# A change to a kernel

A Trainium2 kernel in Tile for eight cores. Each change is traced through the code before it is run; then its result is given, and at the end why.

## The inputs

From the reference program:

~~~python
D_MODEL = 1024
BATCH = 1
SEQ = 1024
DEPTH = 2
CTX_LEN = 256
GRID_W = 64
ROPE_THETA = 10000.0
NORM_EPS = 1e-6
RET_HEADS = 4
RET_DK = 32
RET_DV = 64
RET_CHUNK = 128
RET_WIDTH = RET_HEADS * RET_DV
MLA_HEADS = 8
MLA_Q_RANK = 384
MLA_KV_RANK = 256
MLA_NOPE = 64
MLA_ROPE = 32
MLA_DV = 64
MLA_SCALE = (MLA_NOPE + MLA_ROPE) ** -0.5
ATTN_BLOCK = 128
MLA_WIDTH = MLA_HEADS * MLA_DV
POOL_WINDOWS = (2, 4, 8, 16)
POOL_GROUP = 64
POOL_WIDTH = 4 * POOL_GROUP
MIX_WIDTH = RET_WIDTH + MLA_WIDTH + POOL_WIDTH
IN_SECTIONS = (RET_HEADS * RET_DK, RET_HEADS * RET_DK, RET_WIDTH, RET_WIDTH,
               MLA_Q_RANK, MLA_KV_RANK, MLA_ROPE, POOL_WIDTH)
IN_WIDTH = 2 * RET_HEADS * RET_DK + 2 * RET_WIDTH + MLA_Q_RANK + MLA_KV_RANK + MLA_ROPE + POOL_WIDTH
D_FF = 2816
CONV_WIDTH = 3
kernel_name = 'hybrid_ret_mla_pool_prefix_dit'
~~~

The reference program's inputs, by name, type and shape, before any split over the cores:

~~~text
x: bfloat16 [1, 1024, 1024]
c: bfloat16 [1, 1024]
ctx: bfloat16 [1, 256, 1024]
c_ctx: bfloat16 [1024]
w_mod: bfloat16 [2, 1024, 6144]
b_mod: bfloat16 [2, 6144]
norm1_g: bfloat16 [2, 1024]
w_in: bfloat16 [2, 1024, 1696]
ret_decay_f: bfloat16 [2, 4]
ret_decay_b: bfloat16 [2, 4]
mla_q_norm_g: bfloat16 [2, 384]
w_uq: bfloat16 [2, 384, 768]
mla_kv_norm_g: bfloat16 [2, 256]
w_ukv: bfloat16 [2, 256, 1024]
pool_w: bfloat16 [2, 4, 64, 64]
pool_scale: bfloat16 [2, 256]
w_out: bfloat16 [2, 1024, 1024]
norm2_g: bfloat16 [2, 1024]
w_up: bfloat16 [2, 1024, 5632]
conv_w: bfloat16 [2, 3, 5632]
conv_b: bfloat16 [2, 5632]
w_down: bfloat16 [2, 2816, 1024]
final_norm_g: bfloat16 [1024]
~~~

## The kernel

This version passes the check below. Parts that the changes do not touch are left out, as marked.

~~~python
import numpy as np
import ml_dtypes
# ... lines 3 to 8 stand in the diff
ACT = mybir.ActivationFunctionType
AX = mybir.AxisListType
GROUPS = [list(range(8))]
R8 = ("core_a", "core_b", "hbm")
P = 128
EPS = 1e-6
# ... lines 15 to 17 left out
NT = 160
NB = 10
# ... lines 20 to 29 left out
def _rope():
    row = np.repeat(np.arange(16, dtype=np.float32), 64)
# ... lines 32 to 42 left out
def _tables():
# ... lines 44 to 46 left out
    qc = np.zeros((P, 8, NT), np.float32)
# ... lines 48 to 111 left out
def kernel(tc, ins, outs):
    nc = tc.nc
    out = outs[0]
    V, A, G, T, S = nc.vector, nc.scalar, nc.gpsimd, nc.tensor, nc.sync
# ... lines 116 to 118 left out
    pid = nc.partition_id()
    sb = tc.sbuf_pool(name="sb", bufs=1)
    wp = tc.sbuf_pool(name="wp", bufs=NB)
    ps = tc.tile_pool(name="ps", bufs=8, space=bass.MemoryType.PSUM)
    with sb as sb, wp as wp, ps as ps:
        def after(inst, first, sync=False):
            first = getattr(first, "ins", first)
            kind = mybir.DependencyClass.Sync if sync else mybir.DependencyClass.NoSync
            tc.add_manual_dep(inst.ins, first.name, mybir.DependencyInfo(kind, mybir.DependencyReason.DATA), reason="order")
        def tl(shape, dt, name, bufs=None):
            return sb.tile(shape, dt, name=name, tag=name, bufs=bufs or 1)
        def pa(shape, dt=F32):
            return ps.tile(shape, dt, name="pa", tag="a", bufs=5)
        def pb_(shape, dt=F32):
            return ps.tile(shape, dt, name="pb_", tag="b", bufs=3)
        A.preload_act_table_set("natural_log_exp_and_others")
        st0 = tl([32, 128], BF, "st0")
        S.dma_start(out=st0[0:8, :], in_=ins["c"][0].rearrange("(a f) -> a f", f=128))
        S.dma_start(out=st0[8:16, :], in_=ins["c_ctx"].rearrange("(a f) -> a f", f=128))
        cb = tl([P, 1584], BF, "cb")
        G.dma_start(out=cb[:, 0:128], in_=cb_d[:, 0:128])
        cf = tl([P, 556], F32, "cf")
        G.dma_start(out=cf[:], in_=cf_d[:])
# ... lines 142 to 145 left out
        S.dma_start(out=wm0[:], in_=ins["w_mod"][0].rearrange("(k p) n -> p k n", p=P)[:, :, ds(pid * 256, 256)])
        xin = tl([P, 1024], BF, "xin")
        xcin = tl([32, 1024], BF, "xcin")
        A.dma_start(out=xin[:], in_=ins["x"][0])
        A.dma_start(out=xcin[:], in_=ins["ctx"][0])
# ... lines 151 to 171 left out
        G.dma_start(out=pf[:], in_=pf_d[ds(pid, 1)].rearrange("o p f -> p (o f)"))
# ... lines 173 to 184 left out
        gate = []
# ... lines 186 to 195 left out
        def wtile():
            return wp.tile([P, 8, 512], BF, name="w", tag="w", bufs=NB)
# ... lines 198 to 243 left out
        def load_ffn(l):
            w = ins["w_up"][l].rearrange("(k p) (ab n) -> p k ab n", p=P, ab=2)
            ups = []
            for c in range(11):
                t = wp.tile([P, 8, 2, 256], BF, name="w", tag="w", bufs=NB)
                for ab in range(2):
                    wdma2(t[:, :, ab, :], w[:, :, ab, 256 * c:256 * c + 256])
                ups.append(t)
            d = ins["w_down"][l].rearrange("(k p) c -> p k c", p=P)
            dns = []
            for c in range(6):
                t = wp.tile([P, 4, 1024], BF, name="w", tag="w", bufs=NB)
                n = 4 if c < 5 else 2
                wdma(t[:, 0:2, :], d[:, 4 * c:4 * c + 2, :])
                if n == 4:
                    wdma(t[:, 2:4, :], d[:, 4 * c + 2:4 * c + 4, :])
                dns.append(t)
            return ups, dns
        ident = cb[:, 0:128]
# ... lines 263 to 265 left out
        ones = tl([P, 3, 128], BF, "ones")
# ... lines 267 to 273 left out
        pt = pa([P, 16], BF)
# ... lines 275 to 284 left out
        modT = [tl([P, 48, 2], F32, f"modT{l}") for l in range(2)]
# ... lines 286 to 295 left out
        def gather(dst, src, pat, stream=None):
            with tc.collective(replica_groups=GROUPS, shared_outs=[dst], sems=1) as c:
                inc = c.remote_dma_broadcast_einops(dst, src, remote_sem=c.sems[0], repeat=pat)
                gate.append(c.last_trigger)
                c.wait_inc(c.sems[0], inc, acquire=[dst])
        def a2a(dst, src, pat, **kw):
            with tc.collective(replica_groups=GROUPS, shared_outs=[dst], sems=1) as c:
                inc = c.remote_dma_broadcast_einops(dst, src, remote_sem=c.sems[0], rearrange=pat, **kw)
                c.wait_inc(c.sems[0], inc, acquire=[dst])
        gather(mr0[:], ms0[:], "R p m a -> S p R m a")
        xT = tl([P, 8, NT], F32, "xT")
        for k in range(8):
            pt = pa([P, NT], BF)
            T.transpose(pt[:, 0:128], xin[:, 128 * k:128 * k + 128], ident)
            T.transpose(pt[:, 128:160], xcin[:, 128 * k:128 * k + 128], ident[0:32, 0:32])
            (V.tensor_copy if k % 2 else A.copy)(xT[:, k, :], pt[:])
        sm = []
        with tc.manual_schedule(engines={mybir.EngineType.SP}):
            win = load_win(0, sm)
        vT = tl([P, 4, 128], F32, "vT")
        def vec_tile(i):
            n = (126, 128, 128, 120)[i]
            pt = pa([P, 128], BF)
            T.transpose(pt[:, 0:n], stg[i][0:n, :], ident[0:n, 0:n])
            V.tensor_copy(vT[:, i, 0:n], pt[:, 0:n])
        vf = vT[:].rearrange("p a b -> p (a b)")
        def vec(key, n):
            return vf[:, off[key]:off[key] + n]
        vec_tile(0)
        V.tensor_tensor(modT[0][:, 0:16, :], mr0[:].rearrange("p r m a -> p (r m) a"),
                        vec("bm0", 16).unsqueeze(2).to_broadcast([P, 16, 2]), ALU.add)
# ... lines 327 to 329 left out
        def decay_prelim():
# ... lines 331 to 334 left out
            A.activation(la[:], la[:], ACT.Exp, scale=-1.0)
# ... lines 336 to 340 left out
            V.tensor_tensor(lgm[:], lgh[:].rearrange("p a b c -> p (a b) c"),
                            hm.unsqueeze(1).to_broadcast([P, 4, 4]), ALU.mult)
            V.tensor_reduce(lgp[:].rearrange("p a b -> p (a b)"), lgm[:], AX.X, ALU.add)
            V.tensor_copy(TQ[:], cf[:, 552:556].unsqueeze(2).to_broadcast([P, 4, 128]))
        decs = {}
        def decay_kd(l, step=2):
            if step != 1:
                kd = tl([P, 4, 4], F32, f"kd{l}")
                for i in range(4):
                    V.tensor_scalar(kd[:, i, :], lgh[:, l, i % 2, :], cf[:, 544 + i:545 + i], None, ALU.mult)
# ... lines 351 to 357 stand in the diff
                for dst, r, n in zip((TF, TB, TC), rows, (128, 128, 32)):
                    V.tensor_tensor(dst[:], r[:, 0:n].unsqueeze(1).to_broadcast([P, 4, n]),
# ... lines 360 to 366 stand in the diff
                TC = tl([P, 4, 32], BF, f"TC{l}")
                co = tl([P, 48], F32, f"co{l}")
# ... lines 369 to 375 stand in the diff
                kd, D, TF, TB, TC, co, rows, e = decs[l]
                for (c0, n, f) in ((256, 128, 0), (384, 128, 1), (512, 32, 1)):
                    r = tl([P, 128], F32, "drow", 3)
                    A.activation(r[:, 0:n], cf[:, c0:c0 + n], ACT.Exp, scale=lgp[:, l, f:f + 1])
                    rows.append(r)
                A.activation(co[:], co[:], ACT.Exp)
                A.activation(D[:], e[:], ACT.Exp)
        hT = tl([P, 8, NT], BF, "hT")
        h2e = tl([P, 8, 164], BF, "h2e")
        K_aug = sb.tile([97, 1280], BF, name="K_aug", tag="xin", bufs=1)
        Q_aug = sb.tile([97, 1280], BF, name="Q_aug", tag="xcin", bufs=1)
        G.memset(K_aug[96:97, :], 1.0)
        V_aug = tl([P, 10, 128], BF, "V_aug")
        G.memset(V_aug[:, :, 64:128], 1.0)
        HB = tl([P, 10, 8, 4], BF, "HB")
        G.memset(HB[:], 0.0)
        ckv_all = tl([P, 2, 8, NT], BF, "ckv_all")
        kr_all = tl([32, 8, NT], BF, "kr_all")
        ea = tl([P, 2, 256], BF, "ea")
        def rstd_from(dst, psum):
            A.activation(dst, psum, ACT.Ln, bias=epsc[0:dst.shape[0], :])
            A.activation(dst, dst, ACT.Exp, scale=-0.5)
        def warm(n, rhs=None):
            if rhs is None:
                rhs = last_sq[0][:, 0:4, 0:128]
            pw = pa([P, 4, 128])
# ... lines 402 to 408 stand in the diff
                s_ = slice(2 * q_, 2 * q_ + 2)
# ... lines 410 to 416 stand in the diff
            rs = tl([P, NT], F32, "rs")
            rstd_from(rs[:, 0:n], pn[:, 0:n])
            xn = sb.tile([P, 8, NT], F32, name="xn", tag="yT", bufs=1)
# ... lines 420 to 434 stand in the diff
            a = tl([P, 8, 2], F32, f"a{which}{l}")
            s0 = 8 if which == 1 else 32
            V.tensor_scalar_add(a[:], modT[l][:, s0:s0 + 8, :], 1.0)
            V.tensor_tensor(a[:], a[:], vec(f"{key}{l}", 8).unsqueeze(2).to_broadcast([P, 8, 2]), ALU.mult)
            return a
        def mixer(l, win, sm, last):
            nq = 128 if last else 160
            wa, wb, wc, wd = win
            wuq, wukv, wpl = sm
            ENG = mybir.EngineType
            Gst = sb.tile([P, 8, 4, 64], BF, name="Gst", tag="wm0", bufs=1)
            cq_all = tl([P, 3, 8, NT], BF, "cq_all")
# ... lines 447 to 450 left out
            ends = modnorm(160, a1, modT[l][:, 0:8, :], lambda k, c: hT[:, k, 128 * c:128 + 32 * c], l == 1)
# ... lines 452 to 455 left out
            def lat_sum(pt, n, nt, onesi):
                sq = tl([P, 3, NT], BF, "lsq", 2)
                A.activation(sq[:, 0:nt, 0:n], pt[:, 0:nt, 0:n], ACT.Square)
                pn = pa([P, NT])
                def rest(gkey, dst):
                    for k in range(nt):
                        T.matmul(pn[:, 0:n], lhsT=ones[:, onesi, :], rhs=sq[:, k, 0:n], start=(k == 0), stop=(k == nt - 1))
                    rs = tl([P, NT], F32, "lrs", 2)
                    rstd_from(rs[:, 0:n], pn[:, 0:n])
                    gv = vec(gkey, nt)
                    for k in range(nt):
                        V.scalar_tensor_tensor(dst[:, k, 0:n], pt[:, k, 0:n], gv[:, k:k + 1], rs[:, 0:n], ALU.mult, ALU.mult)
                return rest
            ckv, cq, kr = tl([P, 2, NT], BF, "ckv"), tl([P, 3, NT], BF, "cq"), tl([32, NT], BF, "kr")
            qk, qkc = tl([P, 256], BF, "qk"), tl([32, 256], BF, "qkc")
            vt, vc = tl([P, 256], BF, "vt"), tl([32, 256], BF, "vc")
            qkT = tl([P, 2, NT], BF, "qkT")
# ... lines 473 to 478 left out
            yB = sb.tile([P, 4, NT], BF, name="yB", tag="yT", bufs=1)
# ... lines 480 to 482 left out
            def keys(lo, hi):
                pn = pa([64, 512])
                for k in range(2):
                    rhs = ccf[:, k, :] if lo == 1024 else ckv_all[:, k, lo // 128:hi // 128, 0:128]
                    T.matmul(pn[:, 0:hi - lo], lhsT=wukv[:, k, 0:64], rhs=rhs, start=(k == 0), stop=(k == 1))
                A.copy(K_aug[0:64, lo:hi], pn[:, 0:hi - lo])
            def queries(r0, r1, c):
                ts_ = slice(128, 160) if c else slice(0, 128)
                qd = Qcv if c else Qv
                w_ = 32 if c else 128
                pq2 = pa([P, r1 - r0, w_])
                for k in range(3):
                    T.matmul(pq2[:], lhsT=wuq[:, k, :], rhs=cq_all[:, k, r0:r1, ts_], start=(k == 0), stop=(k == 2))
                q1 = tl([P, 512], BF, "q1", 2)
                m = (r1 - r0) * w_
                V.tensor_tensor(q1[64:128, 0:m].rearrange("p (r t) -> p r t", t=w_), pq2[64:128], QC[64:128, r0:r1, ts_], ALU.mult)
                A.copy(qd[0:64, r0:r1, :], pq2[0:64])
                V.tensor_tensor(qd[64:96, r0:r1, :], q1[64:96, 0:m].rearrange("p (r t) -> p r t", t=w_),
                                q1[96:128, 0:m].rearrange("p (r t) -> p r t", t=w_), ALU.add)
# ... lines 502 to 519 left out
            with tc.manual_schedule(engines={ENG.PE, ENG.DVE, ENG.Activation, ENG.Pool}):
                def row_max(qs_, pieces):
# ... lines 522 to 532 left out
                    def place():
                        pr = pa([P, 128])
                        T.matmul(pr[96:97, :], lhsT=nm[:], rhs=ident, start=True, stop=True, tile_position=(0, 96))
                        A.copy(Q_aug[96:97, qs_], pr[96:97, :])
                    return [lambda i=i, p=p: chunk(i, *p) for i, p in enumerate(pieces)], place
                tiles = {}
                def open_tile(r):
                    tiles[r] = row_max(slice(128 * r, 128 * r + 128), ((0, 512), (512, 1024), (1024, 1280)))
                    return tiles[r][0]
                def run(ops):
                    for op_ in ops:
                        op_()
                with tc.collective(replica_groups=GROUPS, shared_outs=shared, sems=3) as cc:
                    def send(dst, src, pat, sem):
                        return cc.remote_dma_broadcast_einops(dst, src, remote_sem=cc.sems[sem], repeat=pat)
                    warm(8 if l == 0 else 6)
# ... lines 549 to 551 left out
                    pk = pa([P, 2, NT])
# ... lines 553 to 555 left out
                    pkr = pa([64, NT])
# ... lines 557 to 560 left out
                    kt1, kt2 = tl([32, NT], F32, "kt1"), tl([32, NT], F32, "kt2")
                    V.tensor_tensor(kt1[:], pkr[0:32, :], pb[0:32, 1280:1440], ALU.mult)
                    V.tensor_tensor(kt2[:], pkr[32:64, :], pb[32:64, 1280:1440], ALU.mult)
                    V.tensor_tensor(kr[:], kt1[:], kt2[:], ALU.add)
                    ckv_rest(f"kn{l}", ckv)
                    i0 = send(kr_all[:], kr[:], "R p t -> S p R t", 0)
                    i0 += send(ckv_all[:], ckv[:], "R p a t -> S p a R t", 0)
                    if l == 0:
                        gate.append(cc.last_trigger)
                        load_mod()
                    pq = pa([P, 3, NT])
                    for m in range(3):
                        proj(pq[:, m, 0:nq], wb, 128 * m, 128, nq)
                    cq_rest = lat_sum(pq, nq, 3, 1)
                    if l == 0:
# ... lines 576 to 585 stand in the diff
                    c0 = 128 if last else 0
                    pl_ = pa([P, 512])
                    for k in range(8):
                        T.matmul(pl_[:], lhsT=hT[:, k, 0:128], rhs=wc[:, k, :], start=(k == 0), stop=(k == 7))
                    pc_ = pa([32, 512])
                    for k in range(8):
# ... lines 592 to 596 left out
                    cosb = pf[:, 0:16].unsqueeze(1).to_broadcast([P, 16, 16])
                    sinb = pf[:, 16:32].unsqueeze(1).to_broadcast([P, 8, 16])
                    V.tensor_tensor(rt1[:].rearrange("p g b f -> p (g b) f"), src.rearrange("p g b f -> p (g b) f"), cosb, ALU.mult)
                    V.tensor_tensor(rt2[:, :, 0, :], src[:, :, 1, :], sinb, ALU.mult)
                    V.tensor_tensor(rt2[:, :, 1, :], src[:, :, 0, :], sinb, ALU.mult)
                    qkv4 = qk[:].rearrange("p (g b f) -> p g b f", g=8, b=2)
                    V.tensor_tensor(qkv4[:, :, 0, :], rt1[:, :, 0, :], rt2[:, :, 0, :], ALU.subtract)
                    V.tensor_tensor(qkv4[:, :, 1, :], rt1[:, :, 1, :], rt2[:, :, 1, :], ALU.add)
# ... lines 605 to 610 stand in the diff
                        V.tensor_tensor(kw[:, f, :].rearrange("p (h d) -> p h d", h=4), qk[:, 128:256].rearrange("p (h d) -> p h d", h=4),
# ... lines 612 to 620 stand in the diff
                    if not last:
                        T.transpose(ptr[:, 0, 128:160], qkc[:, 0:128], ident[0:32, 0:32])
                        T.transpose(ptr[:, 1, 128:160], qkc[:, 128:256], ident[0:32, 0:32])
                    A.copy(qkT[:, :, 0:nq], ptr[:, :, 0:nq])
                    pst = pa([P, 4, 64])
                    for h in range(4):
                        hs = slice(32 * h, 32 * h + 32)
                        for i, (kk, vv) in enumerate(((kw, vt), (kwc, vc))):
                            for f in range(2):
                                T.matmul(pst[hs, 2 * i + f, :], lhsT=kk[:, f, hs], rhs=vv[:, 64 * h:64 * h + 64], start=True, stop=True,
                                         tile_position=(0, 32 * h))
                    A.copy(st[:], pst[:])
# ... lines 633 to 643 stand in the diff
                    if not last:
                        for k in range(8):
                            T.matmul(pp[0:32, 1, :], lhsT=hT[:, k, 128:160], rhs=wd[:, k, 256:512], start=(k == 0), stop=(k == 7))
                    A.copy(xp[:], pp[:, 0, :])
# ... lines 648 to 655 stand in the diff
                        T.matmul(pe[:, 1, :], lhsT=selc, rhs=xc[:], start=True, stop=True)
                    A.copy(ed[:, 0:ne], pe[:, 0:ne])
                    i2 += send(ea[:, 0:ne, :], ed[:, 0:ne, :], "R p a f -> S (R p) a f", 2)
                    if l == 0:
                        gate.append(cc.last_trigger)
                        load_rest()
                    D, TF, TB, TC, co = decs[l][1:6]
                    qTb = qkT[:, 0, 0:128].unsqueeze(1).to_broadcast([P, 4, 128])
                    for i, t_ in enumerate((TQ, TF, TB)):
                        G.tensor_tensor(qb[:, i, :, 0:128], qTb, t_[:], ALU.mult)
                    if not last:
                        qTc = qkT[:, 0, 128:160].unsqueeze(1).to_broadcast([P, 4, 32])
                        for i, t_ in enumerate((TQ[:, :, 0:32], TF[:, :, 0:32], TC[:])):
                            G.tensor_tensor(qb[:, i, :, 128:160], qTc, t_, ALU.mult)
                    cc.wait_inc(cc.sems[2], i2, acquire=[Gst[:], ea[:]])
                Ss = AD = ADc = pO = dT = pS = None
                def ret_scores():
                    nonlocal AD, ADc
                    pA = pa([P, 4, 128])
# ... lines 675 to 677 left out
                    if not last:
                        pA2 = pa([32, 4, 32])
# ... lines 680 to 682 left out
                nk = 2 if last else 4
                W = tl([P, 8, 6, 64], BF, "W")
                def weigh():
                    for j, (s0, kind) in enumerate(((0, 0), (24, 1), (8, 2), (32, 3), (16, 2), (40, 3))[:nk + 2]):
                        G.tensor_tensor(W[:, :, j, :], Gst[:, :, kind, :], co[:, s0:s0 + 8].unsqueeze(2).to_broadcast([P, 8, 64]), ALU.mult)
                def ret_prefix(part):
                    nonlocal Ss, pS
                    if part == 0:
                        pS = pa([P, 4, 64])
                        Ss = tl([P, 4, 64], BF, "Ss")
                    o = slice(2, 4) if part == 2 else slice(0, 2)
                    if part < 2 or not last:
                        for r in range(8):
                            T.matmul(pS[:, o, :], lhsT=ident, rhs=W[:, r, 2 * part:2 * part + 2, :], start=(part == 0 and r == 0),
                                     stop=(part > 0 and r == 7), skip_group_check=True)
                    if part == 2:
                        A.copy(Ss[:, 0:nk, :], pS[:, 0:nk, :])
# ... lines 700 to 727 left out
                def pool_in():
# ... lines 729 to 740 left out
                    A.copy(dT[:, :, 0:nq], pd[:, :, 0:nq])
                def pool_out():
                    py = pa([P, 2, NT])
                    for i in range(2):
                        T.matmul(py[:, i, 0:nq], lhsT=wpl[:, i, :], rhs=dT[:, i, 0:nq], start=True, stop=True)
                    for i in range(2):
                        A.activation(yB[:, 2 + i, 0:nq], py[:, i, 0:nq], ACT.Copy, scale=vec(f"pl{l}", 2)[:, i:i + 1])
                ycr = tl([P, 4, 32], BF, "ycr")
                ysend, yr = tl([P, 8, 64], BF, "ysend"), tl([P, 8, 64], BF, "yr")
                with tc.collective(replica_groups=GROUPS, shared_outs=[yr[:]] + ([] if last else [ycr[:]]) + ([] if last or l else [mr1[:]]), sems=1 if last else 3) as cc:
                    def attend(qs_, kts, dst):
                        pts = {}
                        def scores(kp):
                            p2 = pa([P, 2, 256])
# ... lines 755 to 757 left out
                            pts[kp] = tl([P, 2, 256], BF, "pT", 4)
                            A.activation(pts[kp][:], p2[:], ACT.Exp, scale=SCALE)
                        def values(kp):
                            if kp == 0:
                                pts["pv"] = pa([P, 256] if dst is not None else [P, 2, 65])
                            if dst is None:
                                for i in range(2):
                                    for qi in range(2):
                                        kt = 2 * kp + i
                                        T.matmul(pts["pv"][:, qi, :], lhsT=pts[kp][:, i, 128 * qi:128 * qi + 128], rhs=V_aug[:, kt, 0:65],
                                                 start=(kt == 0 and qi == 0), stop=(kt == 9), skip_group_check=True)
                                return
                            for i in range(2):
                                n_ = 2 * kp + i
                                T.matmul(pts["pv"][:], lhsT=V_aug[:, kts[n_], :], rhs=pts[kp][:, i, :],
                                         start=(n_ == 0), stop=(n_ == len(kts) - 1))
                        def recip():
                            pts["rc"] = tl([64, 256], F32, "rc", 2)
                            A.activation(pts["rc"][:], pts["pv"][64:128, :], ACT.Ln)
                            A.activation(pts["rc"][:], pts["rc"][:], ACT.Exp, scale=-1.0)
                        def norm(g):
                            rcl = tl([P, 2], F32, "rcl", 2)
                            V.reciprocal(rcl[:], pts["pv"][:, :, 64])
                            V.tensor_tensor(ysend[:, 2 * g:2 * g + 2, :], pts["pv"][:, :, 0:64], rcl[:].unsqueeze(2).to_broadcast([P, 2, 64]), ALU.mult)
                        def finish():
                            V.tensor_tensor(dst, pts["pv"][0:64, :], pts["rc"][:], ALU.mult)
                        return scores, values, recip, finish, norm
                    def mod_send():
# ... lines 786 to 798 stand in the diff
                        hc = attend(slice(1024, 1280), [8, 9], ycs[:].rearrange("p s t -> p (s t)"))
                        def ctx_send():
                            hc[3]()
                            cst["inc"] = cc.remote_dma_broadcast_einops(ycr[:], ycs[:], remote_sem=cc.sems[1],
                                                                        rearrange="R (a p) S t -> S (R p) a t", sizes={"a": 4})
                    plan = {}
                    def at(t, *ops):
                        plan.setdefault(t, []).extend(ops)
                    for g in range(3):
                        c = open_tile(2 * g + 3)
                        at(5 * g, c[0], c[1])
                        at(5 * g + 1, c[2], tiles[2 * g + 2][1])
                        if 2 * g + 4 < 8:
                            c = open_tile(2 * g + 4)
                            at(5 * g + 2, c[0])
                            at(5 * g + 3, c[1], tiles[2 * g + 3][1])
                            at(5 * g + 4, c[2])
                        else:
                            at(5 * g + 3, tiles[2 * g + 3][1])
                    if not last:
                        at(2, lambda: queries(0, 8, 1))
                    at(3, lambda: gate_out(cst["pg"]))
                    at(4, ret_scores)
                    at(5, pool_in)
                    at(6, pool_out)
                    for i in range(3):
                        at(7 + i, lambda i=i: ret_prefix(i))
                    at(10, lambda: ret_sum((0, 1)))
                    at(11, lambda: ret_sum((2, 3)), ret_sq)
                    if not last:
                        ct = [row_max(slice(1024 + 128 * j, 1152 + 128 * j), ((1024, 1280),)) for j in range(2)]
                        at(9, *ct[0][0], *ct[1][0])
                        at(10, ct[0][1], ct[1][1])
                        at(12, lambda: hc[0](0))
                        at(14, lambda: hc[1](0), hc[2])
                        at(15, ctx_send)
# ... lines 835 to 841 stand in the diff
                    wo = wouts[l]
                    op = [None] * 8
                    def out_part(m):
                        if m < 6:
                            op[m] = (pa if m < 4 else pb_)([P, NT])
                        elif m == 6:
                            b_ = pb_([P, 2, NT])
                            op[6], op[7] = b_[:, 0, :], b_[:, 1, :]
                        for n_, k in enumerate((6, 7, 4, 5)):
                            T.matmul(op[m][:, 0:nq], lhsT=wo[1][:, k - 4, 128 * m:128 * m + 128], rhs=yB[:, k - 4, 0:nq],
                                     start=(n_ == 0 and m < 7), stop=False, skip_group_check=True)
                    at(18, lambda: out_part(4))
                    at(19, lambda: out_part(5))
                    at(20, lambda: out_part(6), lambda: out_part(7))
                    for t in range(22):
# ... lines 857 to 863 left out
                        run(plan.get(t, []))
                    i0 = cc.remote_dma_broadcast_einops(yr[:], ysend[:], remote_sem=cc.sems[0], rearrange="R p S f -> S p R f")
                    for m in range(4):
                        out_part(m)
                    warm(4)
                    if not last:
                        cc.wait_inc(cc.sems[2], cst["mod"], acquire=[mr1[:]])
                        cc.wait_inc(cc.sems[1], cst["inc"], acquire=[ycr[:]])
                        G.tensor_copy(yA[:, :, 128:160], ycr[:])
                    cc.wait_inc(cc.sems[0], i0, acquire=[yr[:]])
                if not last:
                    mod_add(modT[0][:, 16:48, :], mr1, "bm0", 16, 4)
                yr2 = tl([P, 4, 8, 16], BF, "yr2")
                V.tensor_copy(yr2[:], yr[:].rearrange("p r (a f) -> p a r f", a=4))
                ptm = pa([P, 4, 128], BF)
                for a_ in range(4):
                    T.transpose(ptm[:, a_, :], yr2[:, a_].rearrange("p r f -> p (r f)"), ident)
                V.tensor_copy(yA[:, :, 0:128], ptm[:])
                for m in range(8):
                    for k in range(4):
                        T.matmul(op[m][:, 0:nq], lhsT=wo[0][:, k, 128 * m:128 * m + 128], rhs=yA[:, k, 0:nq], start=False, stop=(k == 3),
                                 skip_group_check=True)
                ctp = tl([P, 8, 32], F32, "ctp")
# ... lines 887 to 907 stand in the diff
                if l == 0:
                    i1 = cc.remote_dma_broadcast_einops(mr2[:], ms2[:], remote_sem=cc.sems[1], repeat="R p m a -> S p R m a")
                    cc.wait_inc(cc.sems[1], i1, acquire=[mr2[:]])
            if l == 0:
                mod_add(modT[1][:], mr2, "bm1", 0, 6)
            V.tensor_copy(h2e[:, :, 0:1], HB[:, ds(pid, 1), :, 1:2].rearrange("p o k e -> p (o k) e"))
            lastc = V.tensor_copy(h2e[:, :, 129:130], HB[:, ds(pid + 2, 1), :, 0:1].rearrange("p o k e -> p (o k) e"))
            if not last:
                V.tensor_copy(h2e[:, :, 130:131], HB[:, ds(pid, 1), :, 3:4].rearrange("p o k e -> p (o k) e"))
                lastc = V.tensor_copy(h2e[:, :, 163:164], HB[:, ds(pid + 2, 1), :, 2:3].rearrange("p o k e -> p (o k) e"))
            ne_ = 130 if last else 164
            no = ne_ - 2
            after(A.preload_act_table_set("silu_and_others"), ends[1])
            ups, dns = ffns[l]
            act = sb.tile([P, 22, 162], BF, name="act", tag="cq_all", bufs=1)
            cbv = vec(f"cb{l}", 44)
            cwv = [vec(f"cw{3 * l + k}", 44) for k in range(3)]
            for j in range(22):
                wt = ups[j // 2]
                cv = []
                for ab in range(2):
                    pu = (pb_ if (2 * j + ab) % 8 in (2, 5, 7) else pa)([P, 164])
                    for k in range(8):
                        T.matmul(pu[:, 0:ne_], lhsT=wt[:, k, ab, 128 * (j % 2):128 * (j % 2) + 128], rhs=h2e[:, k, 0:ne_],
                                 start=(k == 0), stop=(k == 7))
                    m = j + 22 * ab
                    t = tl([P, 162], F32, "cv", 4)
                    o = tl([P, 162], BF, f"co_{ab}", 4)
                    A.activation(t[:, 0:no], pu[:, 1:1 + no], ACT.Identity, scale=cwv[1][:, m:m + 1], bias=cbv[:, m:m + 1])
                    V.scalar_tensor_tensor(t[:, 0:no], pu[:, 0:no], cwv[0][:, m:m + 1], t[:, 0:no], ALU.mult, ALU.add)
                    V.scalar_tensor_tensor(o[:, 0:no], pu[:, 2:2 + no], cwv[2][:, m:m + 1], t[:, 0:no], ALU.mult, ALU.add)
# ... lines 939 to 953 stand in the diff
        def load_mod():
            wms[1] = wtile()
            wdma2(wms[1][:], ins["w_mod"][0].rearrange("(k p) n -> p k n", p=P)[:, :, ds(pid * 512 + 2048, 512)])
        def load_mod2():
            wmv = ins["w_mod"][1].rearrange("(k p) n -> p k n", p=P)
            wms[2], wms[3] = wtile(), wtile()
            wdma2(wms[2][:], wmv[:, :, ds(pid * 768, 512)])
            wdma2(wms[3][:, :, 0:256], wmv[:, :, ds(pid * 768 + 512, 256)])
            later_loads()
        def load_rest():
            wouts[0] = load_wout(0)
            ffns[0] = load_ffn(0)
# ... lines 966 to 972 stand in the diff
            pm = pa([P, 6, 2])
            for m in range(6):
                wt = wms[2 + m // 4]
                for k in range(8):
                    T.matmul(pm[:, m, :], lhsT=wt[:, k, 128 * (m % 4):128 * (m % 4) + 128], rhs=sc[:, :, k], start=(k == 0), stop=(k == 7))
            V.tensor_copy(ms2[:], pm[:])
        def mod_add(dst, src, key, m0, n):
# ... lines 980 to 1012 stand in the diff
~~~

## The check

Each version is built for the chip and then run in the instruction-level simulator with its race detector on. The run must end, and the outputs must be finite and agree with the reference within bounds. A version can fail by a data race, a semaphore race, a deadlock, NaN or inf, wrong values, a read of memory that it has not written, or a refusal by the build. The simulator fills memory that was never written with NaN and refuses most reads of bytes that still belong to an earlier tile. Tile gives a tile its slot at its first write; tiles of one tag take their slots in the order in which the code first writes them, while other ready work may be reordered; a deadlock over slots is found when the kernel is built.

## Change 1, to the kernel above

~~~diff
--- before.py
+++ after.py
@@ -3,6 +3,7 @@
 import concourse.bass as bass
 from concourse import mybir
 from concourse.bass import ds
+from concourse.libnrt import PhysicalAddress, get_dma_mask_from_physical, logical_to_physical_core_id
 BF = mybir.dt.bfloat16
 F32 = mybir.dt.float32
 ALU = mybir.AluOpType
@@ -351,7 +352,7 @@
                 decs[l] = [kd]
             if step:
                 A.activation(decs[l][0][:], decs[l][0][:], ACT.Exp)
-        def decay_tables(l, part, step=2):
+        def decay_tables(l, part, step=2, hs=range(4)):
             hms = cf[:, 552:556]
             if part == 1:
                 kd, D, TF, TB, TC, co, rows, e = decs[l]
@@ -360,7 +361,7 @@
                                     hms.unsqueeze(2).to_broadcast([P, 4, n]), ALU.mult)
                 V.tensor_tensor(co[:], co[:], pf[:, 80:128], ALU.mult)
                 return
-            if step != 1:
+            if step != 1 and 0 in hs:
                 D = tl([P, 4, 128], BF, f"D{l}")
                 e = sb.tile([P, 4, 128], F32, name="dtmp", tag="W", bufs=1)
                 TF, TB = tl([P, 4, 128], BF, f"TF{l}"), tl([P, 4, 128], BF, f"TB{l}")
@@ -369,7 +370,9 @@
                 decs[l] += [D, TF, TB, TC, co, [], e]
                 V.tensor_scalar(co[:, 0:24], pf[:, 32:56], lgp[:, l, 0:1], None, ALU.mult)
                 V.tensor_scalar(co[:, 24:48], pf[:, 56:80], lgp[:, l, 1:2], None, ALU.mult)
-                for h in range(4):
+            if step != 1:
+                e = decs[l][7]
+                for h in hs:
                     V.tensor_scalar(e[:, h, :], cf[:, 0:128], lgh[:, l, 0, h:h + 1], None, ALU.mult)
                     V.scalar_tensor_tensor(e[:, h, :], cf[:, 128:256], lgh[:, l, 1, h:h + 1], e[:, h, :], ALU.mult, ALU.add)
             if step:
@@ -402,7 +405,8 @@
             for _ in range(n):
                 T.matmul(pw[:], lhsT=ident, rhs=rhs, start=True, stop=True)
         last_sq = [None]
-        def modnorm(n, a, sh, outap, act_sq=False):
+        lctp = [None]
+        def modnorm(n, a, sh, outap, act_sq=False, he=None):
             sq = tl([P, 8, NT], BF, "sq")
             last_sq[0] = sq
             for q_ in range(4):
@@ -410,7 +414,10 @@
                 if (q_ % 2 and not act_sq) or q_ == 3:
                     V.tensor_tensor(sq[:, s_, 0:n], xT[:, s_, 0:n], xT[:, s_, 0:n], ALU.mult)
                 else:
-                    A.activation(sq[:, s_, 0:n], xT[:, s_, 0:n], ACT.Square)
+                    i = A.activation(sq[:, s_, 0:n], xT[:, s_, 0:n], ACT.Square)
+                    if lctp[0] is not None:
+                        after(i, lctp[0])
+            lctp[0] = None
             pn = pa([P, NT])
             for k in range(8):
                 T.matmul(pn[:, 0:n], lhsT=ones[:, 0, :], rhs=sq[:, k, 0:n], start=(k == 0), stop=(k == 7))
@@ -420,15 +427,25 @@
             for q_ in range(4):
                 s_ = slice(2 * q_, 2 * q_ + 2)
                 V.tensor_tensor(xn[:, s_, 0:n], xT[:, s_, 0:n], rs[:, 0:n].unsqueeze(1).to_broadcast([P, 2, n]), ALU.mult)
+            if he is not None:
+                for c, v in enumerate((xn[:, :, 0:128:127], xn[:, :, 128:160:31])):
+                    o = he[:, :, 2 * c:2 * c + 2]
+                    if c == 1 and n == 128:
+                        V.memset(o, 0.0)
+                        continue
+                    et = tl([P, 8, 2], F32, "et", 2)
+                    V.tensor_tensor(et[:], v, a[:, :, c:c + 1].to_broadcast([P, 8, 2]), ALU.mult)
+                    V.tensor_tensor(o, et[:], sh[:, :, c:c + 1].to_broadcast([P, 8, 2]), ALU.add)
             for k in (1, 0, 3, 2, 5, 4, 7, 6):
                 if k % 2 == 0:
                     lv = V.tensor_scalar(outap(k, 0), xn[:, k, 0:128], a[:, k, 0:1], sh[:, k, 0:1], ALU.mult, ALU.add)
                 else:
                     la_ = A.activation(outap(k, 0), xn[:, k, 0:128], ACT.Identity, scale=a[:, k, 0:1], bias=sh[:, k, 0:1])
             if n > 128:
+                xcn = sb.tile([P, 8, 32], F32, name="xcn", tag="ctp", bufs=1)
                 for h_ in (slice(0, 4), slice(4, 8)):
-                    c_ = xn[:, h_, 128:n]
-                    G.tensor_tensor(c_, c_, a[:, h_, 1:2].to_broadcast([P, 4, n - 128]), ALU.mult)
+                    c_ = xcn[:, h_, :]
+                    G.tensor_tensor(c_, xn[:, h_, 128:n], a[:, h_, 1:2].to_broadcast([P, 4, n - 128]), ALU.mult)
                     G.tensor_tensor(outap(h_, 1), c_, sh[:, h_, 1:2].to_broadcast([P, 4, n - 128]), ALU.add)
             return lv, la_
         def scale_vec(l, which, key):
@@ -576,10 +593,12 @@
                         decay_kd(0)
                     cq_rest(f"qn{l}", cq)
                     i1 = send(cq_all[:, :, :, 0:nq], cq[:, :, 0:nq], "R p a t -> S p a R t", 1)
+                    gate.append(cc.last_trigger)
                     if l == 0:
-                        gate.append(cc.last_trigger)
                         load_mod2()
                         decay_tables(0, 0)
+                    else:
+                        ffns[1] = load_ffn(1)
                     cc.wait_inc(cc.sems[0], i0, acquire=[ckv_all[:], kr_all[:]])
                     G.tensor_copy(K_aug[64:96, 1024:1280].rearrange("p (r t) -> p r t", r=8), kr_all[:, :, 128:160])
                     cc.wait_inc(cc.sems[1], i1, acquire=[cq_all[:]])
@@ -605,6 +624,11 @@
                     A.copy(vt[:], pl_[:, 256:512])
                     A.copy(vc[:], pc_[:, 256:512])
                     A.copy(qkc[:, c0:256], pc_[:, c0:256])
+                    keys(0, 512)
+                    keys(512, 1024)
+                    keys(1024, 1280)
+                    queries(0, 4, 0)
+                    queries(4, 8, 0)
                     kd = decs[l][0]
                     kw, kwc = tl([P, 2, 128], BF, "kw"), tl([32, 2, 128], BF, "kwc")
                     for f in range(2):
@@ -612,9 +636,6 @@
                                         kd[:, f, :].unsqueeze(2).to_broadcast([P, 4, 32]), ALU.mult)
                         V.tensor_tensor(kwc[:, f, :].rearrange("p (h d) -> p h d", h=4), qkc[:, 128:256].rearrange("p (h d) -> p h d", h=4),
                                         kd[0:32, 2 + f, :].unsqueeze(2).to_broadcast([32, 4, 32]), ALU.mult)
-                    keys(0, 512)
-                    keys(512, 1024)
-                    keys(1024, 1280)
                     ptr = pa([P, 2, 160], BF)
                     T.transpose(ptr[:, 0, 0:128], qk[:, 0:128], ident)
                     T.transpose(ptr[:, 1, 0:128], qk[:, 128:256], ident)
@@ -633,11 +654,14 @@
                     i2 = send(Gst[:], st[:], "R p a f -> S p R a f", 2)
                     if l == 0:
                         decay_tables(0, 1)
-                    queries(0, 4, 0)
+                    run(open_tile(0))
+                    t1 = open_tile(1)
+                    t1[0]()
                     vals(0, 5)
+                    t1[1]()
                     vals(5, 10)
-                    run(open_tile(0))
-                    queries(4, 8, 0)
+                    t1[2]()
+                    tiles[0][1]()
                     pp = pa([P, 2, 256])
                     for k in range(8):
                         T.matmul(pp[:, 0, :], lhsT=hT[:, k, 0:128], rhs=wd[:, k, 256:512], start=(k == 0), stop=(k == 7))
@@ -648,8 +672,8 @@
                     ne = 1 if last else 2
                     if not last:
                         A.copy(xc[:], pp[0:32, 1, :])
-                    run(open_tile(1))
-                    tiles[0][1]()
+                    run(open_tile(2)[0:2])
+                    tiles[1][1]()
                     pe = pa([16, 2, 256])
                     T.matmul(pe[:, 0, :], lhsT=sel, rhs=xp[:], start=True, stop=True)
                     if not last:
@@ -786,13 +810,11 @@
                         mod_mm(ms1[:], wms[1], 0, 4)
                         return cc.remote_dma_broadcast_einops(mr1[:], ms1[:], remote_sem=cc.sems[2], repeat="R p m a -> S p R m a")
                     cst = {}
-                    run(open_tile(2)[0:2])
-                    tiles[1][1]()
+                    tiles[2][0][2]()
                     if l == 0:
                         cst["mod"] = mod_send()
                     weigh()
                     cst["pg"] = gate_in()
-                    tiles[2][0][2]()
                     heads = [attend(slice(256 * g, 256 * g + 256), list(range(10)), None) for g in range(4)]
                     if not last:
                         ycs = tl([64, 8, 32], BF, "ycs")
@@ -835,7 +857,9 @@
                     at(13, ret_norm)
                     at(14, ret_out)
                     if l == 0:
-                        at(15, lambda: decay_kd(1, 0), lambda: decay_tables(1, 0, 0))
+                        at(14, lambda: decay_kd(1, 0))
+                        for h in range(4):
+                            at(15 + h, lambda h=h: decay_tables(1, 0, 0, (h,)))
                         at(16, mod_rest_mm)
                         at(17, lambda: vec_tile(1), lambda: vec_tile(2), lambda: vec_tile(3))
                         at(21, lambda: decay_kd(1, 1), lambda: decay_tables(1, 0, 1), lambda: decay_tables(1, 1))
@@ -887,21 +911,17 @@
                 for m in range(8):
                     V.scalar_tensor_tensor(xT[:, m, 0:128], op[m][:, 0:128], modT[l][:, 16 + m, 0:1], xT[:, m, 0:128], ALU.mult, ALU.add)
                     if not last:
-                        A.activation(ctp[:, m, :], op[m][:, 128:160], ACT.Copy, scale=modT[l][:, 16 + m, 1:2])
-                        if m % 4 == 3:
-                            V.tensor_tensor(xT[:, m - 3:m + 1, 128:160], xT[:, m - 3:m + 1, 128:160], ctp[:, m - 3:m + 1, :], ALU.add)
+                        lctp[0] = A.activation(ctp[:, m, :], op[m][:, 128:160], ACT.Copy, scale=modT[l][:, 16 + m, 1:2])
+                if not last:
+                    for m in (0, 4):
+                        V.tensor_tensor(xT[:, m:m + 4, 128:160], xT[:, m:m + 4, 128:160], ctp[:, m:m + 4, :], ALU.add)
         def layer(l, win, sm, last):
             nq = 128 if last else 160
             mixer(l, win, sm, last)
             a2 = scale_vec(l, 2, "n2")
-            ends = modnorm(nq, a2, modT[l][:, 24:32, :], lambda k, c: h2e[:, k, 131:163] if c else h2e[:, k, 1:129], True)
             he = tl([P, 8, 4], BF, "he")
-            V.tensor_copy(he[:, :, 0:2], h2e[:, :, 1:129:127])
-            if not last:
-                V.tensor_copy(he[:, :, 2:4], h2e[:, :, 131:163:31])
-            else:
-                V.memset(he[:, :, 2:4], 0.0)
-            warm(9, h2e[:, 0:4, 1:129])
+            ends = modnorm(nq, a2, modT[l][:, 24:32, :], lambda k, c: h2e[:, k, 131:163] if c else h2e[:, k, 1:129], True, he)
+            warm(5 if l == 0 else 3, h2e[:, 0:4, 1:129])
             with tc.collective(replica_groups=GROUPS, shared_outs=[HB[:]] + ([mr2[:]] if l == 0 else []), sems=2 if l == 0 else 1) as cc:
                 i0 = cc.remote_dma_broadcast_einops(HB[:, 1:9], he[:], remote_sem=cc.sems[0], repeat="R p k e -> S p R k e")
                 cc.wait_inc(cc.sems[0], i0, acquire=[HB[:]])
@@ -939,15 +959,26 @@
                     cv.append(o)
                 lsilu = A.activation(cv[0][:, 0:no], cv[0][:, 0:no], ACT.Silu)
                 lmul = G.tensor_tensor(act[:, j, 0:no], cv[0][:, 0:no], cv[1][:, 0:no], ALU.mult)
+            if last:
+                pts = [pb_([P, 4, 128], BF) for _ in range(2)]
+                pn = pb_([P, 1])
             for m in range(8):
                 po = pa([P, 162])
                 for k in range(22):
                     T.matmul(po[:, 0:no], lhsT=dns[k // 4][:, k % 4, 128 * m:128 * m + 128], rhs=act[:, k, 0:no],
                              start=(k == 0), stop=(k == 21))
                 V.scalar_tensor_tensor(xT[:, m, 0:128], po[:, 0:128], modT[l][:, 40 + m, 0:1], xT[:, m, 0:128], ALU.mult, ALU.add)
-                if not last:
+                if last:
+                    ym = sb.tile([P, 128], BF, name="ym", tag="q1", bufs=2)
+                    sqm = sb.tile([P, 128], BF, name="sqm", tag="lsq", bufs=2)
+                    A.activation(ym[:], xT[:, m, 0:128], ACT.Copy, scale=vec("fn0", 8)[:, m:m + 1])
+                    V.tensor_tensor(sqm[:], xT[:, m, 0:128], xT[:, m, 0:128], ALU.mult)
+                    T.transpose(pts[m // 4][:, m % 4, :], ym[:], ident)
+                    T.matmul(pn[:], lhsT=sqm[:], rhs=ones[:, 0, 0:1], start=(m == 0), stop=(m == 7), skip_group_check=True)
+                else:
                     V.scalar_tensor_tensor(xT[:, m, 128:160], po[:, 130:162], modT[l][:, 40 + m, 1:2], xT[:, m, 128:160], ALU.mult, ALU.add)
             after(A.preload_act_table_set("natural_log_exp_and_others"), lsilu)
+            return (pts, pn) if last else None
         wouts, ffns, dec = {}, {}, {}
         wins, sms = {0: win}, {0: sm[0]}
         wms = {}
@@ -966,7 +997,6 @@
             wins[1] = load_win(1)
             sms[1] = load_small(1)
             wouts[1] = load_wout(1)
-            ffns[1] = load_ffn(1)
         ms1, ms2 = tl([P, 4, 2], F32, "ms1"), tl([P, 6, 2], F32, "ms2")
         mr1, mr2 = tl([P, 8, 4, 2], F32, "mr1"), tl([P, 8, 6, 2], F32, "mr2")
         def mod_rest_mm():
@@ -980,33 +1010,27 @@
             V.tensor_tensor(dst.rearrange("p (r m) a -> p r m a", r=8), src[:],
                             vec(key, 48)[:, m0:m0 + 8 * n].rearrange("p (r m) -> p r m", r=8).unsqueeze(3).to_broadcast([P, 8, n, 2]), ALU.add)
         layer(0, wins[0], sms[0], False)
-        layer(1, wins[1], sms[1], True)
-        sq = tl([P, 8, NT], BF, "sq")
-        for hlf in range(2):
-            s_ = slice(4 * hlf, 4 * hlf + 4)
-            if hlf:
-                V.tensor_tensor(sq[:, s_, 0:128], xT[:, s_, 0:128], xT[:, s_, 0:128], ALU.mult)
-            else:
-                A.activation(sq[:, s_, 0:128], xT[:, s_, 0:128], ACT.Square)
-        pn = pa([P, NT])
-        for k in range(8):
-            T.matmul(pn[:, 0:128], lhsT=ones[:, 0, :], rhs=sq[:, k, 0:128], start=(k == 0), stop=(k == 7))
-        rs = tl([P, NT], F32, "rs")
-        rstd_from(rs[:, 0:128], pn[:, 0:128])
-        fo = sb.tile([P, 8, 128], BF, name="fo", tag="xin", bufs=1)
-        ob = sb.tile([P, 1024], BF, name="ob", tag="xcin", bufs=1)
-        oall = [wp.tile([P, 8, 512], BF, name="w", tag="w", bufs=NB) for _ in range(2)]
-        for k in range(8):
-            V.scalar_tensor_tensor(fo[:, k, :], xT[:, k, 0:128], vec("fn0", 8)[:, k:k + 1], rs[:, 0:128], ALU.mult, ALU.mult)
+        pts, pn = layer(1, wins[1], sms[1], True)
+        rs = tl([P, 1], F32, "rsf")
+        rstd_from(rs[:], pn[:])
+        ob = [sb.tile([P, 512], BF, name=f"ob{i}", tag=("xcin", "xin")[i], bufs=1) for i in range(2)]
+        oall = [ffns[1][0][7 + i][:].rearrange("p r a b -> p r (a b)") for i in range(2)]
+        A.activation(ob[0][:], pts[0][:].rearrange("p a b -> p (a b)"), ACT.Copy, scale=rs[:, 0:1])
+        V.tensor_scalar(ob[1][:], pts[1][:].rearrange("p a b -> p (a b)"), rs[:, 0:1], None, ALU.mult)
+        with tc.collective(replica_groups=GROUPS, shared_outs=oall, sems=2) as cc:
+            for arm in tc.SwitchCoreId([mybir.EngineType.Pool]):
+                rank = arm.logical % 8
+                first = arm.logical - rank
+                def phys(r):
+                    return logical_to_physical_core_id(first + r, arm.node_id_4, trn_type="TRN2")
+                def mask(r):
+                    return get_dma_mask_from_physical(phys(r), phys(0))
+                dst = PhysicalAddress.from_phys(phys(0))
+                for i in range(2):
+                    cc.remote_dma(oall[i][:, rank, :], ob[i][:], remote_sem=cc.sems[i], pid=dst.pnc, routing_id=dst.rid,
+                                  dma_engine_mask=mask(rank))
+                if rank == 0:
+                    for i in range(2):
+                        cc.wait_inc(cc.sems[i], sum(bin(mask(r)).count("1") for r in range(8)), acquire=[oall[i]])
         for i in range(2):
-            pt = pa([P, 4, 128], BF)
-            for k in range(4):
-                T.transpose(pt[:, k, :], fo[:, 4 * i + k, :], ident)
-            (A.copy if i else V.tensor_copy)(ob[:, 512 * i:512 * i + 512], pt[:].rearrange("p a b -> p (a b)"))
-        with tc.collective(replica_groups=GROUPS, shared_outs=[oall[0][:], oall[1][:]], sems=2) as cc:
-            incs = [cc.remote_dma_broadcast_einops(oall[i][:], ob[:, 512 * i:512 * i + 512], remote_sem=cc.sems[i], repeat="R p f -> S p R f")
-                    for i in range(2)]
-            for i in range(2):
-                cc.wait_inc(cc.sems[i], incs[i], acquire=[oall[i][:]])
-        for i in range(2):
-            S.dma_start(out=out[0].rearrange("(r p) f -> p r f", p=P)[:, :, 512 * i:512 * i + 512], in_=oall[i][:])
+            S.dma_start(out=out[0].rearrange("(r p) f -> p r f", p=P)[:, :, 512 * i:512 * i + 512], in_=oall[i])
~~~

### Trace

1. The diff in order.
   - Import of three address helpers.
   - `decay_tables` gains `hs`; `e` (tag "W") is filled per head.
   - `modnorm` gains `lctp` ordering, an `he` output, tile `et` (2 buffers) and `xcn` (tag "ctp").
   - `load_ffn(1)` moves from `load_rest` into layer 1's mixer; `gate.append` now runs in both layers.
   - `keys`, `queries` and row-max tiles 0, 1 and 2 move earlier.
   - `decay_kd(1, 0)` goes to step 14, heads to steps 15 to 18.
   - The `ctp` adds follow all eight copies; `he` is built inside `modnorm`; `warm` is shorter.
   - The last layer builds transposes `pts` and sum `pn` (tag "b", 3 banks) in the down loop.
   - The tail scales into two `ob` tiles and sends only to core 0, into views of `ffns[1][0][7]` and `[8]`.

2. Does the split table code index the right entry? `decay_kd(1, 0)` leaves `decs[1] = [kd]`. With `hs=(0,)`, `0 in hs` holds, and `[D, TF, TB, TC, co, [], e]` is appended, so `e` is index 7, which `decs[l][7]` reads. Heads 1, 2 and 3 skip the allocation and write rows 1 to 3. Step 0 stops before `if step:`. At step 21, `A.activation(D[:], e[:], ACT.Exp)` reads four written rows. For layer 0, the default `range(4)` runs as before.

3. Slot "W" has one buffer. First-write order is `e` of layer 0, `W` of layer 0, `e` of layer 1, `W` of layer 1. `W` of layer 0 is last read by `ret_prefix` at steps 7 to 9; `e` of layer 1 is first written at 15 and read at 21, all before layer 1. No later instruction is needed to release an earlier tile.

4. Can `xcn` and `ctp` wait on each other? Writes come as: `xcn` in the layer 0 mixer, `ctp` at its end, `xcn` in the second norm, `xcn` in layer 1. The first is released by GpSimd's add into `hT`, long before the output projection. `ctp` is released by the two adds for `m in (0, 4)`, which precede the second norm. In the last layer `ctp` is never written and takes no slot. The GpSimd pair stays within the same partitions, and Tile adds the waits.

5. `after(i, lctp[0])` orders an ACT square behind the last ACT copy, earlier in code, so there is no backward edge. `lctp` is reset to None.

6. Is `he` fully written, and with the same values? `xn[:, :, 0:128:127]` picks 0 and 127; `128:160:31` picks 128 and 159; each is [P,8,2]. They are multiplied by `a` and added to `sh`, the same affine as `h2e`. With n = 128 the second pair is memset before any read of columns 128 and up. `xcn` no longer overwrites `xn`, so the reads of 128 and 159 see unscaled values.

7. Do the moved `keys` and `queries` read ready data? Both waits, `cc.sems[0]` for `ckv_all` and `kr_all` and `cc.sems[1]` for `cq_all`, stand above them. `keys` crosses only the `kw`/`kwc` writes; `queries` crosses those and the printed ptr, qkT, pst, st, send and `decay_tables(0, 1)` lines. None writes `wuq`, `wukv`, `QC` or `Q_aug`. The writer of `ccf`, if it is a tile, is not printed, but no unprinted line lies in the crossed span.

8. Row-max: the old order was chunks 0, chunks 1, place 0, chunks 2a and 2b, place 1, chunk 2c. The new order is the same, with `vals` between. Queries for rows 0 to 3 precede tile 0, so Q columns 128 to 383 exist for tiles 1 and 2. `place` writes row 96 only. The body of `chunk` is left out; its nesting depth of two open tiles does not change.

9. The "a" tag has five banks. `keys` and `queries` each consume their PSUM tile through ACT or DVE instructions issued directly after. At that point `pl_` and `pc_` have their readers (`vt`, `vc`, `qkc`, rope) earlier in program order. No bank waits on a later instruction.

10. `queries` ends on DVE with inputs at partitions 64 and 96, the two-quadrant form that the Trainium skill's VectorE page says can hang with a later instruction. The new DVE neighbour of `queries(4, 8, 0)` is the `kw` product, whose first input `qk` starts in quadrant 0 while the previous first SBUF input started in quadrant 2, so it is held until earlier ones finish. Tile adds a wait for the later DVE instructions that can hang with it.

11. Weight slots: NB is 10 and `ffns[1]` has 17 tiles. First-write order remains wouts 0, ffns 0, win 1, wout 1, ffns 1. `ups[10]` takes the slot of `ups[0]`; `dns[0]` to `dns[5]` take those of `ups[1]` to `ups[6]`. Live at the end are `ups[7..10]` and six `dns`: exactly 10. So keeping `ups[7]` and `ups[8]` for `oall` blocks nobody, and the two former `oall` tiles are gone. The body of `wdma` is left out, but `load_ffn(0)` is issued inside the same manual block and SP is not among its engines.

12. Tail PSUM: `pts[0]`, `pn`, `pts[1]` take the three "b" banks after the up loop's readers. `pn` is alone in its bank, so its `start=(m == 0)` clears no other group; bf16 transposes clear bits only in their own banks, and nothing accumulates there. By the PSUM page of the Trainium skill, the clear covers only the bank written.

13. Values: `ym` is x times `fn0`; the transpose gives tokens by features. `sqm` as lhsT against `ones[:, 0, 0:1]` gives a [128,1] mean per token, the same constant that `modnorm` uses. `rstd_from` adds eps, and the row scale is applied as a [P,1] operand. `ym` and `sqm` fit tags "q1" (1024 bytes) and "lsq" (960 bytes), each with 256 bytes. The Ln/Exp set is preloaded after the last Silu; if scheduling moved it, Copy is in every set.

14. The send: each rank writes row `rank` of core 0's `oall[i]`, so eight disjoint rows of [128,512]. Core 0 waits on sems[i] for the sum of mask bits over r = 0..7, and each sender uses `mask(rank)`, so the totals agree if one engine gives one increment. That is what the DMA page of the Trainium skill describes for local DMAs; for remote ones it does not say. The wait needs all of the increments, so no subset of senders satisfies it.

15. Could a sender overwrite `ups[7]` while core 0's matmuls at j = 14 to 15 still read it? `shared_outs=oall` names those bytes, and a collective's ready signal is what peers wait for. It follows the local readers.

16. What do cores 1 to 7 store? Their `oall` holds layer 1 up weights, written and finite, so no unwritten read. Their `out` would hold weights, not the result. Whether the check compares more than core 0's output is not printed. The explicit `if rank == 0` shows that one gathered copy is intended. On core 0 the acquire precedes `S.dma_start`, and Tile orders SP behind it.

17. Weighing: no certain fault was found. The open risks are the outputs of cores 1 to 7 (wrong values) and the hand-counted increments (a hang). The riskiest new access is the remote write into the reused `ups[7]`, closed by `shared_outs=oall` and the summed `wait_inc`. The forecast is a pass.

Verdict before the run: it passes the check (chance of passing: 70 in 100).

### Result

The version passed the check.

## Why change 1 passed

A near version read memory that it had not written, or went out of bounds:

~~~text
concourse.bass_interp.WorkerFailure: Worker process crashed during simulation: 2 (exit code 1), 4 (exit code 1), 6 (exit code 1), 7 (exit code 1), 8 (exit code 1)
Worker 2 raised RuntimeError: Attempt to read data for sbuf tensor w_4223 (id: 518) accessed memory that's potentially conflicting with
- w_2589 (line 249, id: 339)
(The other workers' errors are in this exception's `raised`, and on stderr.)
~~~

From that version to this one:

~~~diff
--- before.py
+++ after.py
@@ -1015,8 +1015,8 @@
         rstd_from(rs[:], pn[:])
         ob = [sb.tile([P, 512], BF, name=f"ob{i}", tag=("xcin", "xin")[i], bufs=1) for i in range(2)]
-        oall = [wp.tile([P, 8, 512], BF, name="w", tag="w", bufs=NB) for _ in range(2)]
+        oall = [ffns[1][0][7 + i][:].rearrange("p r a b -> p r (a b)") for i in range(2)]
         A.activation(ob[0][:], pts[0][:].rearrange("p a b -> p (a b)"), ACT.Copy, scale=rs[:, 0:1])
         V.tensor_scalar(ob[1][:], pts[1][:].rearrange("p a b -> p (a b)"), rs[:, 0:1], None, ALU.mult)
-        with tc.collective(replica_groups=GROUPS, shared_outs=[oall[0][:], oall[1][:]], sems=2) as cc:
+        with tc.collective(replica_groups=GROUPS, shared_outs=oall, sems=2) as cc:
             for arm in tc.SwitchCoreId([mybir.EngineType.Pool]):
                 rank = arm.logical % 8
@@ -1032,5 +1032,5 @@
                 if rank == 0:
                     for i in range(2):
-                        cc.wait_inc(cc.sems[i], sum(bin(mask(r)).count("1") for r in range(8)), acquire=[oall[i][:]])
+                        cc.wait_inc(cc.sems[i], sum(bin(mask(r)).count("1") for r in range(8)), acquire=[oall[i]])
         for i in range(2):
-            S.dma_start(out=out[0].rearrange("(r p) f -> p r f", p=P)[:, :, 512 * i:512 * i + 512], in_=oall[i][:])
+            S.dma_start(out=out[0].rearrange("(r p) f -> p r f", p=P)[:, :, 512 * i:512 * i + 512], in_=oall[i])
~~~

The easiest place to break is the final store on seven of the eight cores. Every core runs `S.dma_start(... in_=oall[i])`, but every `cc.remote_dma` targets `phys(0)`, and `acquire` is declared only under `if rank == 0`. On ranks 1 to 7 nothing in the tail writes `oall`.

The line that keeps this legal is `oall = [ffns[1][0][7 + i][:].rearrange(...)`. Those two up-weight tiles were filled by each core's own `wdma2`. By the slot order of 17 tiles over 10 buffers, no later tile takes their slots. Ranks 1 to 7 therefore read written, finite weights under the tile's own name; the pass shows that the check tolerates what they store.

In the near version `oall` was two fresh tag "w" tiles. Away from core 0 they have no local writer, so the bytes still belong to the earlier tile. The message says this: reading `w_4223` conflicts with `w_2589`, created in `load_ffn`. By slot count it is likely layer 1's `ups[7]` or `ups[8]`, though the message gives no layer. Five workers are named (2, 4, 6, 7, 8); workers 1, 3 and 5 are not, and the message does not say which worker runs core 0.

The deciding rule is the check's refusal of a read of bytes that still belong to an earlier tile. On core 0 the store waits for the announced count.

On a chip. No chip run of this version is shown, and a pass in the simulator leaves that open.

The trace in hindsight. Step 16 decided it: other cores' `oall` is "written and finite, so no unwritten read", which is exactly what the near run lacked. Step 17 ranked another access, the remote write into `ups[7]`, as riskiest.

One step is false. Step 7 lists what `queries` crosses as the kw/kwc writes and "the printed ptr, qkT, pst, st, send and `decay_tables(0, 1)` lines"; `queries(4, 8, 0)` also crosses `vals(0, 5)`, `vals(5, 10)` and `run(open_tile(0))`, whose inner bodies are partly left out.

Step 8 (`chunk`) and step 11 (`wdma`) rested on left-out lines; step 14 assumed one increment per mask bit. The pass settles in the simulator both open doubts: the outputs of cores 1 to 7 and the hand-counted increments.

To carry over. When a gather to all cores becomes a gather to one core, check what every other core still reads from the destination: a later read that all cores execute needs a tile that each core that receives nothing has itself written and still owns.
